# A change to a kernel

A Trainium2 kernel in raw Bass. Each change is traced through the code before it is run; then its result is given, and at the end why.

## The inputs

From the reference program:

~~~python
D_MODEL = 1024
BATCH = 1
SEQ = 256
DEPTH = 2
EPS = 1e-6
HG_HEADS = 4
HG_HEAD_DIM = 128
HG_DIM = HG_HEADS * HG_HEAD_DIM
GLA_HEADS = 4
GLA_DK = 64
GLA_DV = 128
GLA_KDIM = GLA_HEADS * GLA_DK
GLA_VDIM = GLA_HEADS * GLA_DV
GLA_RANK = 16
GLA_TAU = 16.0
LA_CHUNK = 64
NSA_HEADS = 8
NSA_KV_GROUPS = 2
NSA_REP = NSA_HEADS // NSA_KV_GROUPS
NSA_DH = 64
NSA_DIM = NSA_HEADS * NSA_DH
NSA_KV_DIM = NSA_KV_GROUPS * NSA_DH
CMP_STRIDE = 16
CMP_BLK = 2 * CMP_STRIDE
CMP_HID = 128
SLC_BLK = 64
N_SEL = 16
WIN = 512
Q_BLOCK = 128
ROPE_THETA = 500000.0
ROT_DIM = NSA_DH // 4
N_BRANCH = 3
FF_DIM = ((8 * D_MODEL // 3 + 255) // 256) * 256
IN_SPLITS = (HG_DIM, HG_DIM, HG_DIM, HG_DIM,
             GLA_KDIM, GLA_KDIM, GLA_VDIM, GLA_RANK, GLA_VDIM,
             NSA_DIM, NSA_KV_DIM, NSA_KV_DIM, NSA_KV_DIM, NSA_KV_DIM, NSA_KV_DIM, NSA_KV_DIM,
             3 * NSA_HEADS,
             N_BRANCH * D_MODEL)
IN_COLS = sum(IN_SPLITS)
CHUNK = 64
N_ODD = DEPTH // 2
def setup_inputs(seed=0):
    out = dict(first_inputs(seed))
    for name, value in second_inputs(seed + 1).items():
        if name != "x":
            out[name + "_2"] = value
    return out
def setup_inputs(seed=0):
    import zlib
    import numpy as np
    out = dict(_drawn_inputs(seed))
    spreads = {}
    factors = {'hg_lb': 2.908,
     'hg_norm_g': 4.204,
     'gla_norm_g': 3.474,
     'cmp_pos_k': 22.271,
     'pool_scale_2': 3.583,
     'rel_bias_2': 4.864,
     'ssm_conv_b_2': 5.849,
     'ssm_D_2': 3.702,
     'ssm_norm_w_2': 3.419,
     'moe_b_group_2': 17.644,
     'moe_b_expert_2': 22.626,
     'cmp_pos_v': 2.886,
     'norm2_g': 3.132}
    for name, (base, spread) in spreads.items():
        noise = np.random.default_rng([zlib.crc32(name.encode()), seed]).standard_normal(out[name].shape)
        drawn = base * np.exp(spread * noise) if base else spread * noise
        out[name] = __import__('jax').numpy.asarray(drawn.astype(out[name].dtype))
    for name, factor in factors.items():
        out[name] = (out[name] * factor).astype(out[name].dtype)
    return out
~~~

## The kernel

This version passes the check below. Parts that the changes do not touch are left out, as marked.

~~~python
from contextlib import ExitStack
import numpy as np
import concourse.bass as bass
from concourse import mybir
ALU = mybir.AluOpType
ACT = mybir.ActivationFunctionType
F32 = mybir.dt.float32
U32 = mybir.dt.uint32
AX_X = mybir.AxisListType.X
P = 128
T = 256
TT = T // P
D = 1024
KD = D // P
DEPTH = 2
# ... lines 16 to 18 left out
BLOCKS = 8
UNIT = BLOCKS * P
RING = 4
BANK = 512
HG_H, HG_D = 4, 128
GLA_H, GLA_DK, GLA_DV, GLA_RANK = 4, 64, 128, 16
GLA_TAU = 16.0
NSA_H, NSA_G, NSA_DH = 8, 2, 64
CMP_STRIDE, CMP_BLK, CMP_HID = 16, 32, 128
NCMP = T // CMP_STRIDE - 1
# ... lines 29 to 33 left out
LEVELS = 7
CHUNK = 64
POOL_WINDOWS = (2, 4, 8, 16)
ATT_H, ATT_DH = 8, 64
# ... lines 38 to 40 left out
SSM_H, SSM_P, SSM_G, SSM_N, SSM_CONV = 32, 64, 8, 128, 4
# ... lines 42 to 45 left out
def columns(spec):
    at, out = 0, {}
    for name, n in spec:
        out[name] = (at, n)
        at += n
    return out, at
# ... lines 52 to 60 stand in the diff
])
PAR2, N_PAR2 = columns([
    ("norm1_0", KD), ("norm1_1", KD), ("norm2_0", KD), ("norm2_1", KD), ("final", KD), ("final_1", KD),
# ... lines 64 to 67 left out
IN_AT = {}
# ... lines 69 to 94 left out
def rows(v):
    return np.broadcast_to(v.reshape(1, -1), (P, v.size))
def pack(spec, total, parts, dtype=np.float32):
    out = np.zeros((P, total), dtype)
    for name, a in parts.items():
        at, n = spec[name]
# ... lines 101 to 104 left out
def bias_of(rel):
    at = np.arange(P)[:, None] - np.concatenate([np.arange(P), np.arange(2 * P) - P])[None, :]
    return rel[:, np.clip(at, -REL, REL) + REL].transpose(1, 0, 2).reshape(P, -1)
def stream_hybrid(w_in, w1k, w1v, br_hg, br_gla, br_nsa, w_out, wg, wu, wd):
    def cols(name):
        at, n = IN_AT[name]
# ... lines 111 to 113 left out
        return np.concatenate([w, w], axis=2).reshape(D, 2 * P)
# ... lines 115 to 120 left out
    for b, w in enumerate((br_hg, br_gla, br_nsa)):
        branch = feature(w)
# ... lines 123 to 143 left out
def constants():
    i = np.arange(P)
    t = np.arange(T)
    s_, t_ = i[:, None], i[None, :]
    upper = (s_ <= t_).astype(np.float32)
    ones = np.ones((P, P), np.float32)
# ... lines 150 to 152 left out
    for base in (0, NSA_DH):
# ... lines 154 to 161 left out
    for base in (0, NSA_DH):
        c[base:base + half], c[base + half:base + ROT] = cos, cos
        s[base:base + half], s[base + half:base + ROT] = -sin, sin
    n = np.arange(32)
    tok = i[:, None, None] + P * np.arange(TT)[None, :, None]
    keep = ((n * CMP_STRIDE + CMP_BLK - 1)[None, None, :] <= tok) & (n < NCMP)[None, None, :]
# ... lines 168 to 176 stand in the diff
        "causal_neg": np.concatenate([causal, zeros, causal], 1),
# ... lines 178 to 184 stand in the diff
    def one(self):
        self.n += 1
        return 1
class InOrder:
    def __init__(self, eng, count):
        self.eng, self.count = eng, count
    def __call__(self, ins):
        ins.then_inc(self.count.sem, self.count.one())
        self.eng.wait_ge(self.count.sem, self.count.n)
class Ring:
# ... lines 195 to 197 left out
        self.place, self.loads, self.limit = 0, [0] * RING, N_UNITS
    def load(self, sp, index, slot):
        sp.dma_start(self.raw[:, slot, :], self.dram[index, :, :]).then_inc(self.raw_full[slot], 16)
# ... lines 201 to 207 left out
class Units:
    def __init__(self, ring, n):
        self.ring, self.first, self.n = ring, ring.place, n
# ... lines 211 to 216 left out
        self.more = [self.first + i + RING < ring.limit for i in range(n)]
# ... lines 218 to 222 left out
    def done(self, i):
        return self.ring.unit_done.sem, self.done0 + i + 1
# ... lines 225 to 227 left out
    def halves(self, i):
        s = (self.first + i) % RING
        return self.ring.high[:, s, :], self.ring.low[:, s, :]
    def scalar(self, act, i):
        if self.more[i]:
            s = (self.first + i) % RING
            act.wait_ge(*self.done(i))
            act.wait_ge(self.ring.raw_full[s], 16 * self.turn[i])
            self.ring.round_high(act, s).then_inc(self.ring.high_done.sem, 1)
    def vector(self, dve, i):
        if self.more[i]:
            dve.wait_ge(self.ring.high_done.sem, self.high0 + i + 1)
            self.ring.take_low(dve, (self.first + i) % RING).then_inc(self.ring.split.sem, 1)
# ... lines 241 to 250 left out
class Product:
    def __init__(self, units, block0, tiles, kt, banks, token_major=False):
        self.units, self.block0, self.kt, self.banks, self.token_major = units, block0, kt, banks, token_major
        self.pairs = []
        for j in range((tiles + 1) // 2):
# ... lines 256 to 258 left out
            else:
                banks.done.n += 1
                done = (banks.done.sem, banks.done.n)
            b = banks.take()
            self.pairs.append((b, banks.reads[b] - 1, done, min(2, tiles - 2 * j)))
    def units_of(self, j):
        lo = self.block0 + 2 * j * self.kt
        hi = lo + self.pairs[j][3] * self.kt
# ... lines 267 to 269 left out
    def wait(self, eng, j):
        eng.wait_ge(*self.pairs[j][2])
# ... lines 272 to 274 left out
    def after_read(self, eng, j):
        eng.wait_ge(self.read(j), self.pairs[j][1] + 1)
    def tensor(self, pe, x, j, only=None):
        b, before, done, tiles = self.pairs[j]
        if before and not only:
            pe.wait_ge(self.banks.read[b], before)
        blk = self.block0 + 2 * j * self.kt
        xh, xl = x
        for m in range(tiles):
# ... lines 284 to 286 left out
            if self.token_major:
                for k in range(self.kt):
# ... lines 289 to 291 left out
                    at = k % 4 * 2 * P
# ... lines 293 to 298 left out
            for k in range(self.kt):
                if blk % BLOCKS == 0 or (m == 0 and k == 0):
                    high, low = self.units.arrived(pe, blk // BLOCKS)
                at = blk % BLOCKS * P
# ... lines 303 to 306 left out
                elif m == tiles - 1 and k == self.kt - 1:
                    ins.then_inc(self.banks.done.sem, 1)
                blk += 1
class Banks:
    def __init__(self, ps, read, done, first, n):
        self.ps, self.read, self.done, self.first, self.n = ps, read, done, first, n
        self.reads, self.turn = [0] * n, 0
    def take(self):
        b = self.turn
# ... lines 316 to 322 stand in the diff
        counts = []
        def signal(name):
            counts.append(Count(sem(name)))
            return counts[-1]
        def sb(name, shape, scope=everywhere, dt=F32):
            return scope.enter_context(nc.sbuf_tensor(name, shape, dt))
        ps = everywhere.enter_context(nc.psum_tensor("ps", [P, 8, BANK], F32))
# ... lines 330 to 339 left out
        sq = sb("sq", [P, KD, T])
        stat = sb("stat", [P, 4, T])
        small = sb("small", [P, 2, 8])
        lb = sb("lb", [P, DEPTH * HG_H])
# ... lines 344 to 349 stand in the diff
            return tile[:, at + lo:at + lo + (w - lo if n is None else n)]
        def P1(name):
            at, w = PAR1[name]
            return par1[:, at:at + w]
        def P2(name):
            at, w = PAR2[name]
            return par2[:, at:at + w]
        ident, ones = C("ident"), C("ones")
        ring = Ring(stream, raw, high, low, [sem(f"raw_full{i}") for i in range(RING)], signal("unit_done"),
# ... lines 359 to 365 stand in the diff
        squares, summed, variance, deviation = (signal(n) for n in ("squares", "summed", "variance", "deviation"))
        to_pe, to_pe2, to_act, to_act2, to_dve, to_dve2, c_ready = (
            signal(n) for n in ("for_tensor", "for_tensor2", "for_scalar", "for_scalar2", "for_vector",
# ... lines 369 to 374 stand in the diff
            return nc.Block()
        def tell(ins, count):
            return ins.then_inc(count.sem, count.one())
        with new_block() as block:
            @block.sync
            def _(sp):
                sp.dma_start(lb[:, :], lb_in).then_inc(loaded, 16)
# ... lines 382 to 386 left out
                sp.wait_ge(loaded, 16 * 5)
            @block.scalar
            def _(act):
                act.dma_start(xT[:, :, :], x_in).then_inc(loaded, 16)
# ... lines 391 to 399 stand in the diff
                    dve.wait_ge(ring.high_done.sem, s + 1)
                    ring.take_low(dve, s).then_inc(ring.split.sem, 1)
# ... lines 402 to 419 left out
        def rms_norm(gain, shift=None, out=None, width=D):
            out, halves = (sq if out is None else out), out is not xT
            with new_block() as block:
                @block.scalar
                def _(act):
# ... lines 425 to 427 left out
                    for k in range(0, KD if halves else 0, 2):
                        act.wait_ge(to_act.sem, to_act.base + k // 2 + 1)
# ... lines 430 to 449 left out
        def low_half(dve, c, x):
            dve.wait_ge(to_dve.sem, to_dve.base + c + 1)
            dve.tensor_tensor(hl[:, 2 * c:2 * c + 2, :], x[:, 2 * c:2 * c + 2, :], hh[:, 2 * c:2 * c + 2, :].bitcast(F32),
                              ALU.subtract)
        def residual_product(n_units, kt, x, gate=None, mods=None):
# ... lines 455 to 504 left out
        with new_block() as block:
            @block.vector
            def _(dve):
# ... lines 508 to 512 left out
                dve.wait_ge(to_dve.sem, to_dve.base + 1)
# ... lines 514 to 516 left out
                dve.wait_ge(to_dve.sem, to_dve.base + 2)
# ... lines 518 to 524 left out
            def _(act):
                for c in range(KD // 2):
                    square_tiles(act, c)
                act.wait_ge(to_act.sem, to_act.base + 1)
                act.activation(lbw[:, 3, :], lbw[:, 1, :], ACT.Exp)
                tell(act.activation(lbw[:, 4, :], lbw[:, 2, :], ACT.Exp), to_dve)
                act.wait_ge(to_act.sem, to_act.base + 2)
                tell(act.activation(lbw[:, 0, :], lbw[:, 5, :], ACT.Ln), to_dve)
        class Projections:
            def __init__(self):
# ... lines 535 to 541 stand in the diff
            def take(self, n):
                self.mine = range(self.mine.stop, self.mine.stop + n)
# ... lines 544 to 552 left out
            def scalar(self, act, p):
                name, prod, j = self.pairs[p]
                units = self.units(p)
                for i in units[:-1]:
                    self.w.scalar(act, i)
                if name in ("hq", "hog", "gog"):
                    dst = {"hq": hq, "hog": hog, "gog": gog}[name]
                    acc = prod.wait(act, j)
                    act.activation(dst[:, 2 * j:2 * j + 2, :], acc.rearrange("p (m t) -> p m t", m=2), ACT.Silu) \
                        .then_inc(prod.read(j), 1)
                self.w.scalar(act, units[-1])
# ... lines 564 to 603 left out
        def log_sigmoid_tail(act, buf, wait_for, tell_to):
            done = InOrder(act, act_step)
            if wait_for is not None:
                act.wait_ge(*wait_for)
# ... lines 608 to 615 stand in the diff
            mine = proj.take(n)
            with new_block() as block:
# ... lines 618 to 625 left out
                def _(dve):
# ... lines 627 to 630 left out
                    dve.wait_ge(to_dve.sem, to_dve.base + 1)
# ... lines 632 to 640 left out
                    dve.wait_ge(to_dve.sem, to_dve.base + 2)
# ... lines 642 to 647 left out
                def _(act):
                    log_sigmoid_tail(act, dist, (to_act.sem, to_act.base + 1), to_dve)
                    proj.scalar(act, mine[0])
                    act.wait_ge(to_act.sem, to_act.base + 2)
                    act.activation(flat(hk[:, :, :]), flat(hk[:, :, :]), ACT.Exp)
                    log_sigmoid_tail(act, dist, (to_act.sem, to_act.base + 3), to_dve)
                    for p in mine[1:]:
                        proj.scalar(act, p)
        def prepare_gla(proj, n):
            mine = proj.take(n)
            with new_block() as block:
# ... lines 659 to 674 left out
                def _(dve):
                    done = InOrder(dve, dve_step)
                    dve.wait_ge(to_dve.sem, to_dve.base + 1)
# ... lines 678 to 680 left out
                    dve.wait_ge(to_dve.sem, to_dve.base + 2)
# ... lines 682 to 687 left out
                    done(dve.scalar_tensor_tensor(flat(gg[:, :, :]), flat(gg[:, :, :]), 0.0, W[:, 2, 0:2 * T],
                                                  ALU.min, ALU.subtract))
                    dve.tensor_scalar(gg[:, :, :], gg[:, :, :], 1.0 / GLA_TAU, None, ALU.mult)
                @block.scalar
                def _(act):
# ... lines 693 to 716 stand in the diff
                    proj.sync(sp)
# ... lines 718 to 749 stand in the diff
                    def pick(step):
# ... lines 751 to 788 stand in the diff
                                                ALU.mult, ALU.add)
                    tell(ins, variance)
# ... lines 791 to 794 left out
                    for h in range(4):
                        ins = dve.scalar_tensor_tensor(
                            W[:, 1, h * T:(h + 1) * T], ps[:, 4 + h // 2, h % 2 * T:(h % 2 + 1) * T],
# ... lines 798 to 819 stand in the diff
                    act.wait_ge(variance.sem, variance.base + 1)
# ... lines 821 to 861 stand in the diff
                        ins = pe.matmul(ps[:, 6 + i, :], ones, flat(sq[:, 2 * i:2 * i + 2, :]), start=True, stop=True)
                    tell(ins, summed)
                    for p in tail:
                        proj.tensor(pe, p)
        def attention(block, items, q_of, k_of, add_of, weight_of, small, prob, turned, values, act_after,
# ... lines 867 to 869 left out
            def _(pe):
                def score(i):
                    if i >= 2:
                        pe.wait_ge(to_pe.sem, to_pe.base + i - 1)
# ... lines 874 to 876 left out
                def turn(i):
                    pe.wait_ge(prob_ready.sem, prob_ready.base + i + 1)
# ... lines 879 to 893 left out
            def _(dve):
                done = InOrder(dve, dve_step)
                def rows_max(i):
                    s = small[:, i % 2, :]
                    dve.wait_ge(score_done.sem, score_done.base + i + 1)
# ... lines 899 to 902 left out
                    dve.wait_ge(to_pe.sem, to_pe.n)
# ... lines 904 to 907 left out
                def normalise(i):
                    s = small[:, i % 2, :]
                    dve.wait_ge(to_dve.sem, to_dve.base + i + 1)
# ... lines 911 to 926 left out
            def _(act):
                def exponentials(i):
                    s = small[:, i % 2, :]
                    act.wait_ge(to_act.sem, to_act.base + i + 1)
                    for t, (lo, hi) in enumerate(parts):
                        ins = act.activation(prob[i % 2][:, lo:hi], prob[i % 2][:, lo:hi], ACT.Exp,
                                             bias=s[:, 2 + t:3 + t], accum_out=s[:, 4 + t:5 + t])
                    tell(ins, to_dve)
# ... lines 935 to 971 left out
            def scalar(self, act, p):
                n, c = divmod(p, 3)
                w, i = self.units[p]
                if c == 1:
                    acc = self.gate[n].wait(act, 0)
                    if n >= 2:
                        self.branch[n - 2].after_read(act, 0)
                    act.activation(self.sig(n), acc, ACT.Tanh, scale=0.5).then_inc(self.gate[n].read(0), 1)
                w.scalar(act, i)
# ... lines 981 to 1265 left out
        ADA = 6 * KD
        class Modulation:
# ... lines 1268 to 1274 left out
            def sync(self, sp, upto):
                if self.loads == 0:
                    sp.dma_start(self.c[:, :], c_in).then_inc(c_loaded, 16)
                for i in range(self.loads, min(upto + 2, ADA)):
# ... lines 1279 to 1281 left out
                    sp.dma_start(self.rows[:, i % 2, :], ada_in[self.layer * ADA + i, :, :]).then_inc(ada_full[i % 2], 16)
            def scalar(self, act):
                act.wait_ge(c_loaded, 16 * (self.layer + 1))
                tell(act.activation(self.c[:, :], self.c[:, :], ACT.Silu), c_ready)
# ... lines 1286 to 1294 left out
            def finish(self, dve):
                dve.wait_ge(ada_used.sem, self.used0 + ADA)
                at, _ = PAR2["ada_b0"]
                both = par2[:, at:at + 2 * ADA].rearrange("p (l n) -> p l n", l=2)
                dve.tensor_tensor(mod[:, self.layer, :], self.now[:, :], both[:, self.layer, :], ALU.add)
        IN_SWIGLU = 32
        def swiglu_hidden(fh, fl, mods):
# ... lines 1302 to 1305 left out
            with new_block() as block:
# ... lines 1307 to 1316 left out
                def _(act):
                    mods.scalar(act)
                    for i in range(KF // 2):
                        w.scalar(act, 4 * i)
                        acc = prod.wait(act, 2 * i)
                        if i >= 4:
                            act.wait_ge(to_act.sem, to_act.base + i - 3)
# ... lines 1324 to 1329 left out
                def _(dve):
                    for i in range(KF // 2):
# ... lines 1332 to 1338 left out
                        dve.wait_ge(to_dve.sem, to_dve.base + i + 1)
# ... lines 1340 to 1342 left out
        for layer in range(DEPTH):
            branches = ExitStack()
            hf = sb(f"hf_{layer}", [P, HG_H, T], branches)
            hq = sb(f"hq_{layer}", [P, HG_H, T], branches)
            hk = sb(f"hk_{layer}", [P, HG_H, T], branches)
            hv = sb(f"hv_{layer}", [P, TT, 512], branches)
            hog = sb(f"hog_{layer}", [P, 4, T], branches)
            gq = sb(f"gq_{layer}", [P, 2, T], branches)
            gk = sb(f"gk_{layer}", [P, 2, T], branches)
            gg = sb(f"gg_{layer}", [P, 2, T], branches)
            gv = sb(f"gv_{layer}", [P, TT, 512], branches)
            glr = sb(f"glr_{layer}", [P, T], branches)
            gates = sb(f"gates_{layer}", [P, TT, 24], branches)
            gog = sb(f"gog_{layer}", [P, 4, T], branches)
            qk = sb(f"qk_{layer}", [P, 10, T], branches)
            vc = sb(f"vc_{layer}", [P, 2, T], branches)
            vsw = sb(f"vsw_{layer}", [P, TT, 2 * P], branches)
# ... lines 1360 to 1372 stand in the diff
                @block.scalar
                def _(act):
                    act.dma_start(par1[:, :], par1_in[layer, :, :]).then_inc(par_loaded, 16)
                    act.wait_ge(par_loaded, 16 * (layer + 1))
            rms_norm(P1("norm1"))
# ... lines 1378 to 1386 stand in the diff
            windows = ring.claim(4)
            mix.claim(mix.turns - 3)
            rope(mix, 1)
# ... lines 1390 to 1421 left out
        def gate(l, i):
# ... lines 1423 to 1486 left out
            bias = sb("bias", [P, ATT_H, 3 * P], pa)
# ... lines 1488 to 1803 left out
            sums = sb("sums", [2 * SSM_H, 3 * P], inner)
# ... lines 1805 to 2100 left out
                    def exponentials(hd):
                        act.wait_ge(bc_done.sem, bc_done.base + hd + 1)
                        if hd >= 4:
                            act.wait_ge(y_done.sem, y_done.base + hd - 3)
                        o = ps[:, 6 + hd % 2, :]
                        act.activation(seg[:, hd % 4, 0:T], o[:, 0:T], ACT.Exp, bias=nacs[:, 0, hd:hd + 1])
                        tell(act.activation(seg[:, hd % 4, T:T + P], o[:, T:T + P], ACT.Exp,
                                            bias=nacs[:, 1, hd:hd + 1]), exp_done)
# ... lines 2109 to 2166 left out
def kernel(x, norm1_g, w_in, hg_lb, hg_norm_g, gla_w2, gla_b, gla_norm_g, cmp_pos_k, cmp_pos_v,
# ... lines 2168 to 2174 left out
    A = np.asarray
    fc = lambda v: feature_columns(A(v))
# ... lines 2177 to 2186 left out
    stream = np.concatenate(units)
# ... lines 2188 to 2199 left out
    par2 = pack(PAR2, N_PAR2, {
# ... lines 2201 to 2203 left out
        "pool_scale": fc(pool_scale_2[0]), "conv_w": np.stack([fc(ssm_conv_w_2[0][i]) for i in range(SSM_CONV)], 1),
        "conv_b": fc(ssm_conv_b_2[0]), "dt_b": rows(A(ssm_dt_bias_2[0])), "a_log": rows(A(ssm_A_log_2[0])),
        "d_skip": fc(np.repeat(A(ssm_D_2[0]), SSM_P)), "ssm_norm": fc(ssm_norm_w_2[0]),
# ... lines 2207 to 2213 stand in the diff
    arrays = {f"in_{n}": np.ascontiguousarray(a) for n, a in arrays.items()}
    aps = {n: nc.dram_tensor(n, a.shape, mybir.dt.from_np(a.dtype), kind="ExternalInput").ap()
# ... lines 2216 to 2221 stand in the diff
~~~

## The check

Each version is built for the chip and then run in the instruction-level simulator with its race detector on. The run must end, and the outputs must be finite and agree with the reference within bounds. A version can fail by a data race, a semaphore race, a deadlock, NaN or inf, wrong values, a read of memory that it has not written, or a refusal by the build. The simulator fills memory that was never written with NaN and refuses most reads of bytes that still belong to an earlier tile.

## Change 1, to the kernel above

~~~diff
--- before.py
+++ after.py
@@ -52,9 +52,10 @@
 CONST, N_CONST = columns([
     ("ident", P), ("ones", P), ("upper", P + P), ("chunk_neg", P), ("count", 4 * 16), ("iota4", 4), ("iota8", 8),
     ("rot", P), ("cos", T), ("sin", T), ("causal_neg", 3 * P), ("cmp_neg", TT * 32), ("cmp_keep", TT * 32),
-    ("level", LEVELS * P),
+    ("level", (LEVELS - 1) * CHUNK), ("eye_chunk", CHUNK),
 ])
 N_KEPT = CONST["rot"][0]
+N_TABLES = (LEVELS + 3) * P
 PAR1, N_PAR1 = columns([
     ("norm1", KD), ("norm2", KD), ("hg_norm", HG_H), ("gla_norm", GLA_H), ("gla_b", 2), ("gla_w2", 2 * P),
     ("pos_k", 16), ("pos_v", 16), ("w2_k", P), ("w2_v", NSA_DH),
@@ -168,9 +169,10 @@
     count = np.stack([w / np.minimum(np.arange(16) + 1, w) for w in POOL_WINDOWS]).astype(np.float32)
     causal = np.where(t_ <= s_, 0.0, NEG).astype(np.float32)
     level = []
-    for lv in range(LEVELS):
+    sc, tc = s_ % CHUNK, t_[:, :CHUNK]
+    for lv in range(LEVELS - 1):
         m = 1 << lv
-        level.append((s_ // (2 * m) == t_ // (2 * m)) & (s_ // m % 2 == 0) & (t_ // m % 2 == 1))
+        level.append((sc // (2 * m) == tc // (2 * m)) & (sc // m % 2 == 0) & (tc // m % 2 == 1))
     return pack(CONST, N_CONST, {
         "ident": np.eye(P, dtype=np.float32), "ones": ones, "upper": np.concatenate([upper, ones], 1),
         "rot": rot, "cos": c, "sin": s,
@@ -178,7 +180,16 @@
         "chunk_neg": np.where(t_ // CHUNK <= s_ // CHUNK, 0.0, NEG).astype(np.float32),
         "cmp_neg": np.where(keep, 0.0, NEG).astype(np.float32), "cmp_keep": keep.astype(np.float32),
         "count": rows(count), "iota4": rows(np.arange(4.0)), "iota8": rows(np.arange(8.0)), "level": np.concatenate(level, 1).astype(np.float32),
+        "eye_chunk": (sc == tc).astype(np.float32),
     })
+def sum_tables():
+    s_, t_ = np.arange(P)[:, None], np.arange(P)[None, :]
+    out = []
+    for lv in range(LEVELS):
+        mid = t_ // (2 << lv) * (2 << lv) + (1 << lv)
+        out.append(np.where(t_ < mid, (s_ > t_) & (s_ < mid), (s_ >= mid) & (s_ <= t_)))
+    out += [s_ > t_, out[-1], s_ <= t_]
+    return np.concatenate(out, 1).astype(np.float32)
 class Count:
     def __init__(self, sem):
         self.sem, self.n, self.base = sem, 0, 0
@@ -316,7 +327,7 @@
         self.turn = (b + 1) % self.n
         self.reads[b] += 1
         return b
-def hybrid_and_moe(nc, stream, const_in, par1_in, lb_in, par2_in, ada_in, c_in, bias_in, x_in, out):
+def hybrid_and_moe(nc, stream, const_in, par1_in, lb_in, par2_in, ada_in, c_in, bias_in, tables_in, x_in, out):
     with ExitStack() as everywhere:
         def sem(name):
             return everywhere.enter_context(nc.semaphore(name))
@@ -344,6 +355,7 @@
         hybrid = ExitStack()
         const1 = sb("hybrid_const", [P, N_CONST - N_KEPT], hybrid)
         par1 = sb("par1", [P, N_PAR1], hybrid)
+        tables = sb("sum_tables", [P, N_TABLES], hybrid, F32R)
         def C(name, lo=0, n=None):
             at, w = CONST[name]
             tile, at = (const, at) if at < N_KEPT else (const1, at - N_KEPT)
@@ -359,7 +371,7 @@
                     signal("high_done"), signal("unit_split"))
         banks = Banks(ps, [sem(f"bank_read{i}") for i in range(4)], signal("bank_done"), 0, 4)
         mix_banks = Banks(ps, [sem(f"mix_bank_read{i}") for i in range(2)], banks.done, 2, 2)
-        loaded = sem("inputs_loaded")
+        loaded, tables_loaded = sem("inputs_loaded"), sem("tables_loaded")
         par_loaded = sem("layer_parameters_loaded")
         stored = sem("output_stored")
         dve_step, act_step, pool_step = signal("dve_step"), signal("act_step"), signal("pool_step")
@@ -369,6 +381,8 @@
                                 "for_vector2", "silu_of_c_ready"))
         pv_done, pt_ready, pt_done, score_done, prob_ready = (
             signal(n) for n in ("values_weighted", "transposed_ready", "transposed", "scores_done", "probs_ready"))
+        def flat(a):
+            return a.rearrange("p a b -> p (a b)")
         def new_block():
             for c in counts:
                 c.base = c.n
@@ -391,9 +405,12 @@
                 act.dma_start(const[:, :], const_in[:, 0:N_KEPT]).then_inc(loaded, 16)
                 act.dma_start(const1[:, :], const_in[:, N_KEPT:N_CONST]).then_inc(loaded, 16)
                 act.dma_start(par2[:, :], par2_in).then_inc(loaded, 16)
+                act.dma_start(flat(sq[:, :, :])[:, 0:N_TABLES], tables_in).then_inc(tables_loaded, 16)
                 for s in range(RING):
                     act.wait_ge(ring.raw_full[s], 16)
                     ring.round_high(act, s).then_inc(ring.high_done.sem, 1)
+                act.wait_ge(tables_loaded, 16)
+                act.copy(tables[:, :], flat(sq[:, :, :])[:, 0:N_TABLES])
             @block.vector
             def _(dve):
                 for s in range(RING):
@@ -535,7 +552,8 @@
                 self.w = ring.claim(sum(n for _, n in UNITS1[:15]))
                 self.pairs, at = [], 0
                 for name, n in UNITS1[:15]:
-                    prod = Product(self.w, at * BLOCKS, n, KD, banks, name in ("hi", "gv", "nvsw"))
+                    prod = Product(self.w, at * BLOCKS, n, KD, banks if len(self.pairs) < 7 else mix_banks,
+                                   name in ("hi", "gv", "nvsw"))
                     self.pairs += [(name, prod, j) for j in range((n + 1) // 2)]
                     at += n
                 self.mine = range(0)
@@ -608,8 +626,6 @@
             done(act.activation(buf, buf, ACT.Abs))
             done(act.activation(buf, buf, ACT.Exp, scale=-1.0))
             tell(act.activation(buf, buf, ACT.Ln, bias=1.0), tell_to)
-        def flat(a):
-            return a.rearrange("p a b -> p (a b)")
         def prepare_hgrn(layer, proj, n):
             c, dist = W[:, 1, :], W[:, 2, :]
             c3, dist3 = (a.rearrange("p (h t) -> p h t", h=HG_H) for a in (c, dist))
@@ -693,24 +709,36 @@
                     for p in mine:
                         proj.scalar(act, p)
                     log_sigmoid_tail(act, W[:, 2, 0:2 * T], (to_act.sem, to_act.base + 1), to_dve2)
-        def linear_attention(q, k, v, g, tiles, dk, gate, gain, branch, proj, n_steps, n_tail):
+        g_turned, g_high, g_low, sums_ready, sums_taken, decays_taken, late_scores = (
+            signal(n) for n in ("gates_turned", "gates_rounded", "gates_split", "gate_sums_ready", "gate_sums_taken",
+                                "decays_taken", "late_scores_copied"))
+        def linear_attention(q, k, v, g, tiles, dk, gate, gain, branch, decays, proj, n_steps, n_tail):
             taken = list(proj.take(n_steps + n_tail))
             mine, tail = taken[:n_steps], taken[n_steps:]
             n = tiles * T
-            b = W[:, 0, 0:n]
-            b4 = b.rearrange("p (f t s) -> p f t s", f=tiles, t=TT)
             fold = [W[:, 1, 0:n], W[:, 2, 0:n]]
-            decay = [flat(sq[:, 4 * i:4 * i + tiles, :]) for i in range(2)]
+            gh, gl = (rounded[:, i * 2 * BANK:(i + 1) * 2 * BANK].rearrange("p (t n) -> p t n", t=TT) for i in range(2))
             qf, kf = flat(q[:, :, :]), flat(k[:, :, :])
-            steps = LEVELS + 2
-            per_head = P // dk
-            def head(buf3, h, t):
-                lo = h % per_head * dk
-                return buf3[lo:lo + dk, h // per_head, t * P:(t + 1) * P]
+            per_head, wide = P // dk, tiles * P
+            fills = tiles
+            LAST = LEVELS + 1
+            s6 = W[:, 0, 0:BANK].rearrange("p (i t) -> p i t", i=8)
+            cross = W[:, 0, BANK:2 * BANK].rearrange("p (h t) -> p h t", h=4)
+            def decay(lv):
+                return decays[lv // 2 % 2][:, lv % 2, :]
+            def head(buf3, h, t, lo=0, m=P):
+                at = h % per_head * dk
+                return buf3[at:at + dk, h // per_head, t * P + lo:t * P + lo + m]
             def place(h, t):
-                return (t, h) if per_head == 1 else (h % 2, 2 * t + h // 2)
+                return (0, 4 * t + h) if per_head == 1 else (h % 2, 2 * t + h // 2)
             def cross_place(h):
-                return h if per_head == 1 else h % 2 * 2 + h // 2
+                return (0, h) if per_head == 1 else (h % 2, h // 2)
+            group = 8 // per_head
+            def slot(h, t):
+                i, c = place(h, t)
+                return i * group + c
+            def bank_of(step):
+                return 4 + step % 2 * 2
             with new_block() as block:
                 @block.sync
                 def _(sp):
@@ -718,32 +746,21 @@
                 @block.vector
                 def _(dve):
                     done = InOrder(dve, dve_step)
-                    for f in range(tiles):
+                    def split_gates():
+                        dve.wait_ge(g_high.sem, g_high.base + 1)
                         for t in range(TT):
-                            ins = dve.tensor_tensor_scan(b4[:, f, t, :], ones, g[:, f, t * P:(t + 1) * P], 0.0,
-                                                         ALU.mult, ALU.add)
-                    done(ins)
+                            ins = dve.tensor_tensor(gl[:, t, 0:wide], ps[:, t, 0:wide], gh[:, t, 0:wide].bitcast(F32),
+                                                    ALU.subtract)
+                        tell(ins, g_low)
                     def halves(a, lv):
                         m = 1 << lv
                         v4 = a.rearrange("p (n two m) -> p n two m", two=2, m=m)
                         return v4[:, :, 0, :], v4[:, :, 1, :]
-                    def exponents(lv):
-                        if lv >= 2:
-                            dve.wait_ge(to_pe.sem, to_pe.base + lv - 1)
-                        first, second = halves(b, lv)
-                        e1, e2 = halves(decay[lv % 2], lv)
-                        ref = first[:, :, (1 << lv) - 1:1 << lv].broadcast_to(list(first.shape))
-                        dve.tensor_tensor(e1, ref, first, ALU.subtract)
-                        if lv < LEVELS:
-                            ins = dve.tensor_tensor(e2, second, ref, ALU.subtract)
-                        else:
-                            ins = dve.tensor_copy(e2, second)
-                        tell(ins, to_act)
                     def weigh(lv):
-                        dve.wait_ge(to_dve.sem, to_dve.base + lv + 1)
+                        dve.wait_ge(decays_taken.sem, decays_taken.base + fills * (lv // 2 + 1))
                         if lv >= 2:
                             dve.wait_ge(score_done.sem, score_done.base + lv)
-                        e1, e2 = halves(decay[lv % 2], lv)
+                        e1, e2 = halves(decay(lv), lv)
                         f1, f2 = halves(fold[lv % 2], lv)
                         dve.tensor_tensor(f1, halves(kf, lv)[0], e1, ALU.mult)
                         tell(dve.tensor_tensor(f2, halves(qf, lv)[1], e2, ALU.mult), to_pe)
@@ -751,38 +768,28 @@
                         dve.wait_ge(score_done.sem, score_done.base + step + 1)
                         if step:
                             dve.wait_ge(prob_ready.sem, prob_ready.base + step)
-                        bank = 4 + step % 2 * 2
-                        if step == 0:
-                            for i in range(2):
-                                ins = dve.tensor_tensor(
-                                    scores[:, 4 * i:4 * i + 4, :],
-                                    ps[:, bank + i, :].rearrange("p (h t) -> p h t", h=4),
-                                    ident.unsqueeze(1).broadcast_to([P, 4, P]), ALU.mult)
-                        elif step <= LEVELS:
-                            mask = C("level", (step - 1) * P, P).bitcast(U32).unsqueeze(1).broadcast_to([P, 4, P])
-                            for i in range(2):
-                                ins = dve.copy_predicated(scores[:, 4 * i:4 * i + 4, :], mask,
-                                                          ps[:, bank + i, :].rearrange("p (h t) -> p h t", h=4))
-                        else:
-                            for i in range(per_head):
-                                w = 4 // per_head
-                                ins = dve.tensor_copy(cross[:, i * w:(i + 1) * w, :],
-                                                      ps[:, bank + i, 0:w * P].rearrange("p (h t) -> p h t", h=w))
+                        for i in range(per_head):
+                            to = scores[:, i * group:(i + 1) * group, :]
+                            seen = ps[:, bank_of(step) + i, 0:group * CHUNK].rearrange("p (h t) -> p h t", h=group)
+                            if step == 0:
+                                ins = dve.tensor_tensor(to, seen, C("eye_chunk").unsqueeze(1)
+                                                        .broadcast_to([P, group, CHUNK]), ALU.mult)
+                            else:
+                                mask = C("level", (step - 1) * CHUNK, CHUNK).bitcast(U32).unsqueeze(1) \
+                                    .broadcast_to([P, group, CHUNK])
+                                ins = dve.copy_predicated(to, mask, seen)
                         tell(ins, prob_ready)
-                    exponents(0)
-                    for step in range(steps):
-                        if step + 1 < LEVELS + 1:
-                            exponents(step + 1)
-                        if step < LEVELS + 1:
+                    split_gates()
+                    for step in range(LAST + 1):
+                        if step < LAST:
                             weigh(step)
-                        pick(step)
+                        if step < LEVELS:
+                            pick(step)
                         if step:
                             for p in mine[step - 1:step]:
                                 proj.vector(dve, p)
-                    for p in mine[steps - 1:]:
+                    for p in mine[LAST:]:
                         proj.vector(dve, p)
-                    dve.wait_ge(to_act.sem, to_act.base + LEVELS + 1)
-                    dve.wait_ge(to_pe.sem, to_pe.base + LEVELS + 1)
                     dve.wait_ge(summed.sem, summed.base + 1)
                     for i in range(2):
                         ins = dve.tensor_scalar(W[:, 0, i * BANK:(i + 1) * BANK], ps[:, 6 + i, :], 1.0 / 128, EPS,
@@ -798,22 +805,44 @@
                             gain[:, h:h + 1], W[:, 0, h * T:(h + 1) * T], ALU.mult, ALU.mult)
                     done(ins)
                     tell(dve.tensor_tensor(W[:, 1, :], W[:, 1, :], flat(gate[:, :, :]), ALU.mult), to_act)
-                    dve.wait_ge(to_dve.sem, to_dve.base + LEVELS + 2)
+                    dve.wait_ge(to_dve.sem, to_dve.base + 1)
                     dve.tensor_tensor(flat(yl[:, branch, :, :]), W[:, 1, :], flat(yh[:, branch, :, :]).bitcast(F32),
                                       ALU.subtract)
                     for p in tail[1:]:
                         proj.vector(dve, p)
                 @block.scalar
                 def _(act):
-                    for lv in range(LEVELS + 1):
-                        act.wait_ge(to_act.sem, to_act.base + lv + 1)
-                        tell(act.activation(decay[lv % 2], decay[lv % 2], ACT.Exp), to_dve)
-                        if lv >= 2:
-                            for p in mine[lv - 2:lv - 1]:
-                                proj.scalar(act, p)
-                    for p in mine[LEVELS - 1:]:
-                        proj.scalar(act, p)
+                    act.wait_ge(g_turned.sem, g_turned.base + 1)
+                    for t in range(TT):
+                        ins = act.copy(gh[:, t, 0:wide], ps[:, t, 0:wide])
+                    tell(ins, g_high)
+                    def exponentials(pair):
+                        for f in range(fills):
+                            i = pair * fills + f
+                            act.wait_ge(sums_ready.sem, sums_ready.base + i + 1)
+                            if pair >= 2:
+                                act.wait_ge(to_pe.sem, to_pe.base + 2 * (pair - 1))
+                            to = decays[pair % 2].rearrange("p l (f t s) -> p f t l s", f=fills, t=TT)
+                            seen = ps[:, i % 2, :].rearrange("p (t l s) -> p t l s", t=TT, l=2)
+                            tell(act.activation(to[:, f, :, :, :], seen, ACT.Exp), decays_taken)
+                    exponentials(0)
+                    for step in range(LAST + 1):
+                        if step in (1, 3, 5):
+                            exponentials((step + 1) // 2)
+                        for p in mine[step:step + 1]:
+                            proj.scalar(act, p)
+                    act.wait_ge(score_done.sem, score_done.base + LEVELS + 1)
+                    for i in range(per_head):
+                        act.copy(s6[0:CHUNK, i * group:(i + 1) * group, :],
+                                 ps[0:CHUNK, bank_of(LEVELS) + i, 0:group * CHUNK].rearrange("p (h t) -> p h t", h=group))
+                    act.wait_ge(score_done.sem, score_done.base + LAST + 1)
+                    for i in range(per_head):
+                        w = 4 // per_head
+                        ins = act.copy(cross[:, i * w:(i + 1) * w, :],
+                                       ps[:, bank_of(LAST) + i, 0:w * P].rearrange("p (h t) -> p h t", h=w))
+                    tell(ins, late_scores)
                     act.wait_ge(pv_done.sem, pv_done.base + 1)
+                    act.wait_ge(to_pe.sem, to_pe.base + LAST)
                     for i in range(2):
                         ins = act.activation(flat(sq[:, 2 * i:2 * i + 2, :]), ps[:, 4 + i, :], ACT.Square)
                     tell(ins, squares)
@@ -821,41 +850,77 @@
                     tell(act.activation(W[:, 0, :], W[:, 0, :], ACT.Sqrt), deviation)
                     for p in tail[:1]:
                         proj.scalar(act, p)
-                    act.wait_ge(to_act.sem, to_act.base + LEVELS + 2)
+                    act.wait_ge(to_act.sem, to_act.base + 1)
                     tell(act.copy(flat(yh[:, branch, :, :]), W[:, 1, :]), to_dve)
                     for p in tail[1:]:
                         proj.scalar(act, p)
                 @block.tensor
                 def _(pe):
-                    for step in range(steps):
+                    for t in range(TT):
+                        for f in range(tiles):
+                            ins = pe.transpose(ps[:, t, f * P:(f + 1) * P], g[:, f, t * P:(t + 1) * P], ident)
+                    tell(ins, g_turned)
+                    def gate_sums(pair):
+                        for f in range(fills):
+                            i = pair * fills + f
+                            if i >= 2:
+                                pe.wait_ge(decays_taken.sem, decays_taken.base + i - 1)
+                            for t in range(TT):
+                                o = ps[:, i % 2, t * T:(t + 1) * T]
+                                at = pair * T + (t * T if pair == 3 else 0)
+                                m = tables[:, at:at + T]
+                                pe.matmul(o, gh[:, t, f * P:(f + 1) * P], m, start=True, stop=False)
+                                ins = pe.matmul(o, gl[:, t, f * P:(f + 1) * P], m, start=False, stop=True)
+                            tell(ins, sums_ready)
+                    for step in range(LAST + 1):
                         if step:
                             pe.wait_ge(to_pe.sem, to_pe.base + step)
                         if step >= 2:
                             pe.wait_ge(prob_ready.sem, prob_ready.base + step - 1)
-                        bank = 4 + step % 2 * 2
                         f3 = fold[(step - 1) % 2].rearrange("p (f t) -> p f t", f=tiles)
-                        for t in range(TT if step <= LEVELS else 1):
-                            for h in range(4):
+                        for h in range(4):
+                            if step == LAST:
+                                i, c0 = cross_place(h)
+                                ins = pe.matmul(ps[:, bank_of(step) + i, c0 * P:(c0 + 1) * P], head(f3, h, 0),
+                                                head(f3, h, 1), start=True, stop=True)
+                                continue
+                            for t in range(TT):
                                 i, c0 = place(h, t)
-                                out_ = ps[:, bank + i, c0 * P:(c0 + 1) * P]
-                                if step == 0:
-                                    a, c = head(k, h, t), head(q, h, t)
-                                elif step <= LEVELS:
-                                    a = c = head(f3, h, t)
-                                else:
-                                    a, c = head(f3, h, 0), head(f3, h, 1)
-                                ins = pe.matmul(out_, a, c, start=True, stop=True)
+                                out_ = ps[:, bank_of(step) + i, c0 * CHUNK:(c0 + 1) * CHUNK]
+                                if step == LEVELS:
+                                    ins = pe.matmul(out_[0:CHUNK, :], head(f3, h, t, 0, CHUNK),
+                                                    head(f3, h, t, CHUNK, CHUNK), start=True, stop=True)
+                                    continue
+                                a, c = (k, q) if step == 0 else (f3, f3)
+                                for j in range(P // CHUNK):
+                                    lo = j * CHUNK
+                                    ins = pe.matmul(out_[lo:lo + CHUNK, :], head(a, h, t, lo, CHUNK),
+                                                    head(c, h, t, lo, CHUNK), start=True, stop=True)
                         tell(ins, score_done)
+                        if step == 0:
+                            pe.wait_ge(g_low.sem, g_low.base + 1)
+                            gate_sums(0)
+                        if step in (1, 3, 5):
+                            gate_sums((step + 1) // 2)
                         for p in mine[step:step + 1]:
                             proj.tensor(pe, p)
-                    pe.wait_ge(prob_ready.sem, prob_ready.base + steps)
+                    pe.wait_ge(prob_ready.sem, prob_ready.base + LEVELS)
+                    pe.wait_ge(late_scores.sem, late_scores.base + 1)
                     for h in range(4):
-                        o = ps[:, 4 + h // 2, h % 2 * T:(h % 2 + 1) * T]
-                        vh = [v[:, t, h * P:(h + 1) * P] for t in range(TT)]
-                        own = [scores[:, 4 * place(h, t)[0] + place(h, t)[1], :] for t in range(TT)]
-                        pe.matmul(o[:, 0:P], vh[0], own[0], start=True, stop=True)
-                        pe.matmul(o[:, P:T], vh[1], own[1], start=True, stop=False)
-                        ins = pe.matmul(o[:, P:T], vh[0], cross[:, cross_place(h), :], start=False, stop=True)
+                        cols = slice(h * P, (h + 1) * P)
+                        for t in range(TT):
+                            o = ps[:, 4 + h // 2, h % 2 * T + t * P:h % 2 * T + (t + 1) * P]
+                            i = slot(h, t)
+                            for j in range(P // CHUNK):
+                                part = slice(j * CHUNK, (j + 1) * CHUNK)
+                                ins = pe.matmul(o[:, part], v[part, t, cols], scores[part, i, :], start=True,
+                                                stop=(j == 0 and t == 0), skip_group_check=True)
+                            ins = pe.matmul(o[:, CHUNK:P], v[0:CHUNK, t, cols], s6[0:CHUNK, i, :], start=False,
+                                            stop=(t == 0), skip_group_check=True)
+                            if t:
+                                i, c0 = cross_place(h)
+                                ins = pe.matmul(o, v[:, 0, cols], cross[:, i * (4 // per_head) + c0, :], start=False,
+                                                stop=True, skip_group_check=True)
                     tell(ins, pv_done)
                     pe.wait_ge(squares.sem, squares.base + 1)
                     for i in range(2):
@@ -1360,13 +1425,13 @@
             yh = sb(f"yh_{layer}", [P, 3, 4, T], branches, F32R)
             yl = sb(f"yl_{layer}", [P, 3, 4, T], branches, F32R)
             W = sb(f"W_{layer}", [P, 3, 4 * T], branches)
-            scores = sb(f"scores_{layer}", [P, 8, P], branches)
-            cross = sb(f"cross_{layer}", [P, 4, P], branches)
+            scores = sb(f"scores_{layer}", [P, 8, CHUNK], branches)
+            rounded = sb(f"rounded_{layer}", [P, 4 * BANK], branches, F32R)
             cstat = sb(f"cstat_{layer}", [P, 4, 16], branches)
             kcd = sb(f"kcd_{layer}", [P, 2 * NCMP], branches)
             vcm = sb(f"vcm_{layer}", [P, NSA_G * NSA_DH], branches)
             hid = sb(f"hid_{layer}", [P, 2, 2 * NCMP], branches)
-            both = sb(f"window_halves_{layer}", [P, 2, 16, 2 * (2 * NCMP + 2)], branches, F32R)
+            both = rounded[:, :].rearrange("p (i j c) -> p i j c", i=2, j=16)
             pc = W[:, 1, 0:BANK].rearrange("p (t h n) -> p t h n", t=TT, h=NSA_H)
             ptc = W[:, 2, 0:BANK].rearrange("p (i t) -> p i t", i=4)
             with new_block() as block:
@@ -1378,9 +1443,13 @@
             proj = Projections()
             project(proj, 4)
             prepare_hgrn(layer, proj, 3)
-            linear_attention(hq, hk, hv, hf, HG_H, HG_D, hog, P1("hg_norm"), 0, proj, 6, 2)
+            linear_attention(hq, hk, hv, hf, HG_H, HG_D, hog, P1("hg_norm"), 0,
+                             [sq[:, :, :].rearrange("p (l f) t -> p l (f t)", l=2),
+                              qk[:, 0:8, :].rearrange("p (l f) t -> p l (f t)", l=2)], proj, 6, 2)
             prepare_gla(proj, 1)
-            linear_attention(gq, gk, gv, gg, GLA_H * GLA_DK // P, GLA_DK, gog, P1("gla_norm"), 1, proj, 4, 2)
+            linear_attention(gq, gk, gv, gg, GLA_H * GLA_DK // P, GLA_DK, gog, P1("gla_norm"), 1,
+                             [sq[:, 4 * i:4 * i + 4, :].rearrange("p (l f) t -> p l (f t)", l=2) for i in range(2)],
+                             proj, 4, 2)
             assert proj.mine.stop == len(proj.pairs)
             mix = Mix()
             mix.claim(3)
@@ -2207,7 +2276,7 @@
         "w_dt": k_major(ssm[:, SSM_IN + KX * P:]), "router_0": router(0), "router_1": router(1),
         "router_b0": router_bias(0), "router_b1": router_bias(1)})
     arrays = {"stream": stream, "const": constants(), "par1": par1, "par2": par2,
-              "lb": np.concatenate([fc(hg_lb[l]) for l in range(DEPTH)], 1), "bias": bias_of(A(rel_bias_2[0])), "c": rows(A(c_2)),
+              "lb": np.concatenate([fc(hg_lb[l]) for l in range(DEPTH)], 1), "bias": bias_of(A(rel_bias_2[0])), "tables": sum_tables(), "c": rows(A(c_2)),
               "ada": np.concatenate([A(ada_w_2[l]).T.reshape(-1, P, D) for l in range(2)]),
               "xT": A(x)[0].T.reshape(KD, P, T).transpose(1, 0, 2)}
     nc = bacc.Bacc("TRN2", target_bir_lowering=False, num_devices=1)
@@ -2216,6 +2285,6 @@
            for n, a in arrays.items()}
     out = nc.dram_tensor("out", (P, KD, T), F32, kind="ExternalOutput").ap()
     hybrid_and_moe(nc, aps["in_stream"], aps["in_const"], aps["in_par1"], aps["in_lb"], aps["in_par2"], aps["in_ada"], aps["in_c"], aps["in_bias"],
-                   aps["in_xT"], out)
+                   aps["in_tables"], aps["in_xT"], out)
     r = run_bass_kernel_spmd(nc, [arrays], core_ids=[0])
     return np.ascontiguousarray(r.results[0]["out"].transpose(2, 1, 0).reshape(1, T, D))
~~~

### Trace

1. Hunks in order.
- Constants: `level` shrinks to 6×64 columns, with `eye_chunk` (64) and `N_TABLES` = 1280 added.
- `constants()` builds the chunk masks. `sum_tables()` is new.
- A new `tables` tile (F32R) is staged through `sq` on semaphore `tables_loaded`. `flat` moves up.
- `Projections` gives later products `mix_banks` (banks 2 and 3).
- `linear_attention` turns the gates into banks 0 and 1, splits them into `rounded`, and sums them by matmul. It keeps scores per 64-token chunk, puts `s6`/`cross` in `W[:, 0]`, and has a new value product in banks 4 and 5.
- Allocations: `scores` is halved, `cross` is removed, and `both` becomes a view of `rounded`.
- Calls pass `decays` in `sq` and `qk`. The kernel arguments gain `tables`.

2. Does the memory grow too far? Changes in bytes per partition: tables +5120, constants −(896−448)·4 = −1792, scores −2048, cross −2048, and `rounded` replaces `both` at 8192 for 8192. The net is −768. `both` has c = 2048/32 = 64, the old 2·(2·15+2). Space closes.

3. Are the tables right? `out[-1]` is evaluated before the `+=`, so table 8 repeats level 6. There are ten tables. Pair p reads columns 256p and up. Pair 3 reads tables 6 and 7 at t=0 (768..1023), and tables 8 and 9 at t=1 (1024..1279). `s_ > t_` gives the old `ref - first` for level 7, and `s_ <= t_` gives the old cumulative `second`. The widths match 1280.

4. Who writes `tables` first? The DMA fills `sq[0:1280]`, ACT waits `tables_loaded` ≥ 16 and copies into the F32R tile, in the opening block. This closes.

5. Gates. The transposes write bank t, columns f·128, which is 512 fp32 at most. ACT copies to `gh` and signals `g_high`. DVE waits for it, subtracts and signals `g_low`. PE waits `g_low` before `gate_sums(0)` overwrites bank 0. Both operands of the sum matmul are F32R. Each `start=True` over o at t=1 clears bits only after the t=0 group has finished, so nothing is lost.

6. Refill of banks 0 and 1: fill i waits `decays_taken` ≥ i−1. Fill 2 needs 1, fill 6 needs 5, and fill 15 needs 14. Each is the exp that read fill i−2. Exponentials pair 2 overwrites `decays[0]` after `to_pe` ≥ 2, when weighs 0 and 1 are finished. Pair 3 waits 4. `weigh(7)` waits 4·4 = 16 fills for HGRN and 8 for GLA.

7. Can the loop block? ACT runs exponentials(0) before step 0, while PE issues gate_sums(0) after its step 0 scores. At step 1 PE scores need `to_pe` 1, which is weigh(0), which needs 4 fills. gate_sums(1) fill 6 needs `decays_taken` 5, which ACT gives in its step 1, after proj.scalar(mine[0]), whose product PE issued in step 0. Step 5 repeats this for pair 3, and weigh(6) comes later. At step 8 PE waits `prob_ready` 7, which is pick(6). After the loop it waits `prob_ready` 7 and `late_scores`, which needs score_done 9. No cycle shows.

8. Bank choice: `len(self.pairs) < 7` is tested per product, so a two-pair product starting at pair 6 would put pair 7 in bank 3 through `banks`. Pair 9 through `mix_banks` would then reach bank 3 with `before` 0. If ACT reads pair 7, gate_sums(1) fill 6 orders that read before PE's pair 9. The order of `UNITS1` is left out, so a DVE reader cannot be excluded. This stays only possible. Whether projections write `qk` during the HGRN block also rests on that list.

9. Scores. HGRN: `place` is (0, 4t+h), eight 64-column slots in one bank. Chunk j writes partitions 64j..64j+63, a legal start. GLA heads at row 0 and row 64 go to separate banks. Steps 0..6 are picked with the identity or levels 0..5. Step 7 takes keys 0..63 against queries 64..127, copied to `s6` on 64 partitions. Step 8 gives the cross block. The mathematics covers every pair s ≤ t.

10. Value product, h = 0, t = 0, bank 4. j=0: columns 0..63, `start=True`. j=1: columns 64..127, `start=True`. `s6`: columns 64..127, `start=False`, whose bits the j=1 write has just set, so it adds. This is right.

11. Same head, t = 1, o = columns 256−128..255 of bank 4. j=0 writes columns 128..191 with `start=True` and sets their bits. j=1 writes 192..255, again `start=True`. What does that flag clear? The Trainium skill's PSUM page says the first-matmul flag clears the written-bits of the whole 2 KiB bank on every quadrant written, leaving data alone. M is 128, so all four quadrants are covered. The bits of columns 128..191 are now clear and only 192..255 are set again.

12. Next, `s6` adds into 192..255, correctly. Then `ins = pe.matmul(o, v[:, 0, cols], cross[...], start=False, stop=True, skip_group_check=True)` spans 128..255. Over 192..255 it adds. Over 128..191 the bits are clear, so it overwrites: the in-chunk contribution of tokens 128..191 is lost. The removed code started `o[:, P:T]` once and added once, so it had no such gap. `skip_group_check=True` silences a group check and restores no bit.

13. Does another head or layer escape? h=1 puts t=1 at columns 384..511 with the same order, and h=2 and h=3 do likewise in bank 5. GLA runs the same loop. All heads lose the current-chunk part, diagonal included, for tokens 128..191. The values stay finite: the overwritten result is `v[0]` times cross. The norm rescales them but cannot recover them.

14. Row tiles: `v[part, t, cols]` with part 64..127 sits at row 64, and part 0..63 at row 0, with K = 64. Both write one bank in all quadrants back to back. The same PSUM page warns that different row tiles writing one bank at the same time collide. The GLA scores avoid this by bank, but the value product does not. Whether the race detector models two queue-ordered PE writes this way is not shown by the printed lines. This is a second, less certain fault.

15. Tail: the squares wait `pv_done` and `to_pe` ≥ 8, so `sq` is free of decays. `W[:, 0]` is overwritten only after `summed`, after the value product. Counters `to_act`/`to_dve` now use base+1, since the removed exponent signals are gone. These agree.

16. Weighing: the lost partial sum at t = 1 happens on every schedule and touches a quarter of the tokens in both branches. The row-tile collision and the bank 3 reuse are possible only. The forecast is finite but wrong values, through the second `start=True` in a bank whose first columns are still to be added to.

Verdict before the run: it gives wrong values (chance of passing: 16 in 100).

### Result

The version failed with a data race.

~~~text
PsumBankConflict: PSUM bank conflict (core 0): PE WRITE(ps) and the earlier PE WRITE(ps) both use PSUM bank 4, partitions 0-31, and nothing orders them: the earlier instruction is PE instruction #805 and engine PE is only synchronized with PE instructions through #804. PSUM collision: two Tensor Engine matmuls from different row tiles (stationary operands at SBUF partitions 0 and 64, tiling mode 64x128) write the same PSUM bank quadrant (partitions 0-127 and 0-127) without ordering. The PE array runs different row tiles of one tiling mode concurrently; on trn2 this is NRT error 1004 (PSUM_COLLISION) at 4 or more fp32 columns per matmul and silently wrong sums at 1-2 columns.
Prior Instruction I-1534 :  PE Matmult wait:S[late_scores_copied]>=1 out=[dt.float32@ps_set+2048:[[4096, 128], [1, 64]]] in=[dt.float32@scores_0_set:[[512, 64], [1, 64]], dt.float32@hv_0_set:[[1024, 64], [1, 128]]] start_tensor_calc=True stop_tensor_calc=True tile_size=(64, 128) tile_position=(0, 0) 
Current Instruction I-1535 :  PE Matmult out=[dt.float32@ps_set+2112:[[4096, 128], [1, 64]]] in=[dt.float32@scores_0_set+32768:[[512, 64], [1, 64]], dt.float32@hv_0_set+65536:[[1024, 64], [1, 128]]] start_tensor_calc=True stop_tensor_calc=False tile_size=(64, 128) tile_position=(64, 0) 
~~~

## Trying a fix

Step 14 found the collision: I-1534 and I-1535 are the `j=0` and `j=1` value matmuls, row tiles 0 and 64, both in bank 4 without a wait between. A repair must order each switch of row tile. Steps 11 and 12's lost sums need `cross` to start the group at `t = 1`.

~~~diff
--- before.py
+++ after.py
@@ -842,5 +842,5 @@
                                        ps[:, bank_of(LAST) + i, 0:w * P].rearrange("p (h t) -> p h t", h=w))
                     tell(ins, late_scores)
-                    act.wait_ge(pv_done.sem, pv_done.base + 1)
+                    act.wait_ge(pv_done.sem, pv_done.base + 4 * TT * (P // CHUNK) + 1)
                     act.wait_ge(to_pe.sem, to_pe.base + LAST)
                     for i in range(2):
@@ -907,19 +907,20 @@
                     pe.wait_ge(prob_ready.sem, prob_ready.base + LEVELS)
                     pe.wait_ge(late_scores.sem, late_scores.base + 1)
+                    done = InOrder(pe, pv_done)
                     for h in range(4):
                         cols = slice(h * P, (h + 1) * P)
                         for t in range(TT):
                             o = ps[:, 4 + h // 2, h % 2 * T + t * P:h % 2 * T + (t + 1) * P]
+                            if t:
+                                i, c0 = cross_place(h)
+                                pe.matmul(o, v[:, 0, cols], cross[:, i * (4 // per_head) + c0, :], start=True,
+                                          stop=False, skip_group_check=True)
                             i = slot(h, t)
                             for j in range(P // CHUNK):
                                 part = slice(j * CHUNK, (j + 1) * CHUNK)
-                                ins = pe.matmul(o[:, part], v[part, t, cols], scores[part, i, :], start=True,
-                                                stop=(j == 0 and t == 0), skip_group_check=True)
+                                done(pe.matmul(o[:, part], v[part, t, cols], scores[part, i, :], start=(t == 0),
+                                               stop=(j == 0), skip_group_check=True))
                             ins = pe.matmul(o[:, CHUNK:P], v[0:CHUNK, t, cols], s6[0:CHUNK, i, :], start=False,
-                                            stop=(t == 0), skip_group_check=True)
-                            if t:
-                                i, c0 = cross_place(h)
-                                ins = pe.matmul(o, v[:, 0, cols], cross[:, i * (4 // per_head) + c0, :], start=False,
-                                                stop=True, skip_group_check=True)
+                                            stop=True, skip_group_check=True)
                     tell(ins, pv_done)
                     pe.wait_ge(squares.sem, squares.base + 1)
~~~

Each `j` matmul now raises `pv_done` and PE waits for it, so row tile 64 runs alone between two row-0 matmuls. The count becomes 4·2·2 = 16 plus the final `tell`, hence 17 for ACT. At `t = 1` `cross` sets the bits of all 128 columns before the chunk sums add. No memory or semaphore is added. What remains is a fault hidden later, in GLA, in `qk` or in the bank 3 reuse of step 8. Chance of passing: 75 in 100.

The patched version failed with a data race.

~~~text
PsumBankConflict: PSUM bank conflict (core 0): Activation READ(ps) and the earlier PE WRITE(ps) both use PSUM bank 1, partitions 0-31, and nothing orders them: the earlier instruction is PE instruction #4736 and engine Activation is only synchronized with PE instructions through #4734. Two engines may not access one 2048-byte PSUM bank within the same 32-partition quadrant at the same time, reads included and whether or not their bytes overlap (here partitions 0-127 on PE and 0-127 on Activation): the bank is one single-ported RAM per partition and the hardware does not arbitrate. On trn2 the NEFF runs to completion and NRT reports TRAINIUM_NC_ERROR_TYPE_PSUM_COLLISION (NRT_EXEC_COMPLETED_WITH_ERR, code 1004), a colliding read can return corrupted data and a colliding Activation or DVE write is mostly dropped; measured for every pairing of a PE write, an Activation read or write and a DVE read or write in one block, clean across quadrants and across banks. Order the two with a semaphore wait, or put them on different banks. (neuron-cc's scheduler fences such pairs, in a pass concours
~~~

### A second try, on top of the first

The first fault is gone: the run passes PE #805, and another fault shows; the message is cut at its end. Now Activation reads bank 1 with PE synchronized through #4734, against a PE write #4736. That fits `exponentials(0)` reading HGRN fill 3 while `proj.tensor` of pair 7 writes bank 1, without a `decays_taken` wait. It likely comes from step 8's straddle: `len(self.pairs) < 7` also places pair 7 of a product starting at pair 6 in `banks`. Layer 0 then takes 8 pairs, and likely 4 + 22 + 4 in the output, SwiGLU and down products: 38. Layer 1 begins at bank 2, so pair 7 gets (2 + 7) mod 4 = 1. The test must count the product's last pair, keeping every pair in this block off banks 0 and 1.

~~~diff
--- before.py
+++ after.py
@@ -553,5 +553,6 @@
                 self.pairs, at = [], 0
                 for name, n in UNITS1[:15]:
-                    prod = Product(self.w, at * BLOCKS, n, KD, banks if len(self.pairs) < 7 else mix_banks,
+                    prod = Product(self.w, at * BLOCKS, n, KD,
+                                   banks if len(self.pairs) + (n + 1) // 2 <= 7 else mix_banks,
                                    name in ("hi", "gv", "nvsw"))
                     self.pairs += [(name, prod, j) for j in range((n + 1) // 2)]
~~~

A product reaching past pair 6 now lies wholly in banks 2 and 3, so gate sums meet no projection. If pairs 6 and 7 are one product, 6 pairs remain in `banks` and 16 go to `mix_banks`. The 6 leaves the same turn as the old 22, modulo 4. Pair 6 may reuse a bank of pairs 0 to 3, likely read in the earlier block. The straddle rests on left-out `UNITS1`, and a later fault may still show. Chance of passing: 82 in 100.

The patched version passed the check.

The pass confirms a product across pairs 6 and 7: without one, the last patch would change nothing. The 4 + 22 + 4 count remains a guess at left-out lines. The message is cut before it prints its two instructions, so `exponentials(0)` against pair 7 in layer 1 is inferred. "The test must count the product's last pair" is too strong; choosing banks per pair would also keep pair 7 off banks 0 and 1. In the first try, "A repair must order each switch of row tile" is too strong as well: contracting all 128 rows, with zeros in the unused rows of the scores, leaves no row tiles to order. Nor do the lost sums need `cross` first: by the bit rule, `start=False` on the `j=1` product at t = 1 would keep them too. Both reported faults are cured, though the patched version was not run on a chip. The reordered `cross` was never tested alone.

## Why change 1 failed

The Trainium skill's PSUM page decides the first fault: different row tiles of one tiling mode may not write one bank × quadrant at the same time. Disjoint columns do not help, and queue order is not enough. Before the change `vh[t]` took all 128 rows of `v`, so HGRN and GLA value products had no row-64 tile. On a chip, matmuls of 64 columns would raise error 1004, which the page gives for 4 or more fp32 columns.

The second fault falls under the page's rule for two engines: any access of one bank × quadrant by both needs an order, even at disjoint columns. The new gate sums use fixed banks 0 and 1. A projection's `before` counts only the reads of earlier products that took its bank from the same `Banks` object, not the exponentials' reads, while PE's last `decays_taken` wait before pair 7, at fill 3, covers only the reads of fills 0 and 1. Before the change no gate sums stood in those banks, and the projections' own read counts were enough.

The trace in hindsight. Step 14 named the real pair, then weakened it: "Whether the race detector models two queue-ordered PE writes this way is not shown". Step 16 ranked it "possible only". The start partitions and the shared bank are fixed in the printed `v[part, t, cols]` and `o[:, part]`, on every schedule. The PSUM page it cited already gives this as an error. It also comes first: the pair is at h = 0, t = 0, while the overwrite of steps 11 and 12 needs t = 1. Step 16's forecast of finite but wrong values therefore missed the failure that was reported.

That overwrite agrees with the page's bit rule, but no run tested it, since the check stopped earlier.

Step 8 saw that a product could straddle pair 6, but followed it only into bank 3. `banks` keeps its turn from layer to layer, so the same product can start elsewhere in layer 1. Step 6 compared fills with fills only, not with projections in the same banks.

To carry over. When a change splits a matmul's contraction into partition slices, list each piece's start partition and output bank × quadrant. Pieces of one tiling mode from different row tiles into the same bank × quadrant can collide unless more than queue order, such as a wait, orders them, even at disjoint columns. When a change gives fixed banks a new use, follow every rotating allocation that can reach those banks through all layers, to the last pair of each product.
